# A change to a kernel

A Trainium2 kernel in raw Bass. Each change is traced through the code before it is run; then its result is given, and at the end why.

## The inputs

From the reference program:

~~~python
D_MODEL = 1024
BATCH = 1
SEQ = 256
DEPTH = 1
D_MIX = D_MODEL
ATT_WIDTH = D_MIX // 2
POOL_WIDTH = D_MIX - ATT_WIDTH
HEAD_DIM = 64
N_HEADS = ATT_WIDTH // HEAD_DIM
IDX_HEADS = 4
IDX_DIM = 64
IDX_ROPE_DIM = 32
INDEX_TOPK = 256
POOL_WINDOWS = (2, 4, 8, 16)
N_POOL_GROUPS = len(POOL_WINDOWS)
POOL_CH = POOL_WIDTH // N_POOL_GROUPS
D_FF = 2816
ROPE_THETA = 10000.0
NORM_EPS = 1e-6
Q_BLOCK = 128
IN_SPLITS = (ATT_WIDTH, ATT_WIDTH, ATT_WIDTH, IDX_HEADS * IDX_DIM, IDX_DIM, IDX_HEADS, POOL_WIDTH)
IN_COLS = sum(IN_SPLITS)
CHUNK = 128
A_WIDTH = D_MODEL
A_HEADS = 8
A_HEAD_DIM = A_WIDTH // A_HEADS
B_WIDTH = D_MODEL
B_GROUPS = 16
B_GROUP_DIM = B_WIDTH // B_GROUPS
CONV_WIDTH = 3
D_FF_2 = ((8 * D_MODEL // 3 + 127) // 128) * 128
N_IN = 2 * A_WIDTH + 3 * B_WIDTH + 2 * D_MODEL
EPS = 1e-6
_drawn_inputs = setup_inputs
def setup_inputs(seed=0):
    out = dict(first_inputs(seed))
    for name, value in second_inputs(seed + 1).items():
        if name != "x":
            out[name + "_2"] = value
    return out
def setup_inputs(seed=0):
    import zlib
    import numpy as np
    out = dict(_drawn_inputs(seed))
    spreads = {}
    factors = {'ffn1_norm': 2.995,
     'q_norm': 8.0,
     'k_norm': 8.0,
     'ffn2_norm': 6.077,
     'sgu_norm_2': 36.528,
     'sgu_b_2': 33.128,
     'ffn2_norm_2': 29.32,
     'pool_scale': 3.932,
     'ffn1_norm_2': 8.0,
     'mix_norm_2': 4.77}
    for name, (base, spread) in spreads.items():
        noise = np.random.default_rng([zlib.crc32(name.encode()), seed]).standard_normal(out[name].shape)
        drawn = base * np.exp(spread * noise) if base else spread * noise
        out[name] = __import__('jax').numpy.asarray(drawn.astype(out[name].dtype))
    for name, factor in factors.items():
        out[name] = (out[name] * factor).astype(out[name].dtype)
    return out
~~~

## The kernel

This version passes the check below. Parts that the changes do not touch are left out, as marked.

~~~python
from contextlib import ExitStack
import numpy as np
import concourse.bass as bass
from concourse import mybir
F32 = mybir.dt.float32
F32R = mybir.dt.float32r
BF16 = mybir.dt.bfloat16
ALU = mybir.AluOpType
ACT = mybir.ActivationFunctionType
AX = mybir.AxisListType
P = 128
D = 1024
S = 256
KC = D // P
TT = S // P
FF = 2816
FC = FF // P
HEADS, HD = 8, 64
ATT = HEADS * HD
# ... lines 20 to 24 left out
EPS = 1e-6
SGU_HEADS = 8
CONV = 3
BW = 1024
# ... lines 29 to 33 left out
TOK_K = BW // 512
# ... lines 35 to 45 left out
COLS = {"ffn1": 0, "mix": 8, "ffn2": 16, "ffn1_2": 24, "mix_2": 32, "ffn2_2": 40, "final": 48, "sgu": 56,
# ... lines 47 to 51 left out
UNSEL, NEG, MASKED = -3.0e38, -2.0e38, -1.0e30
def build(nc, stream, x_in, cols_in, rows_in, const_in, sgu_w_in, pool_w_in, out):
    ctx = ExitStack()
    with ctx:
        def sb(name, shape, dt=F32):
            return ctx.enter_context(nc.sbuf_tensor(name, shape, dt))
        def sem(name):
            return ctx.enter_context(nc.semaphore(name))
# ... lines 60 to 65 left out
        x_sq = sb("x_sq", [P, KC, S])
# ... lines 67 to 71 left out
        r_col = sb("r_col", [P, TT])
        r_col16 = sb("r_col16", [P, TT])
        cols = sb("cols", [P, NCOLS])
        rows = sb("rows", [P, 2 * HD + SGU_HEADS * P])
# ... lines 76 to 79 left out
        zeros = sb("zeros", [P, 512], BF16)
        spare = sb("spare", [P, 1])
        end_tile = sb("end_tile", [P, 4, TT])
# ... lines 83 to 91 stand in the diff
        mix_hi, mix_lo = mix_hl[:, :, 0, :], mix_hl[:, :, 1, :]
        ya_hi, ya_lo = ya_hl[:, :, 0, :], ya_hl[:, :, 1, :]
        yb_hi, yb_lo = yb_hl[:, :, 0, :], yb_hl[:, :, 1, :]
        q_tok = sb("q_tok", [P, 2 * TT, ATT])
        qk_a = sb("qk_a", [P, 2 * TT, ATT])
        qk_b = x_sq[:].rearrange("p (a b) s -> p a (b s)", b=2)
        v_tok = sb("v_tok", [P, TT, D])
        u_tok = v_tok[:, :, ATT:2 * ATT]
        qk_ss = sb("qk_ss", [P, 2 * TT * HEADS])
        qk_ms = sb("qk_ms", [P, 2 * TT * HEADS])
# ... lines 102 to 107 stand in the diff
        idx_w = sb("idx_w", [P, TT, IH])
        idx_t = tmp[:].rearrange("p a s -> p (a s)")[:, 0:4 * TT * (IH + 2) * IROT // 2].rearrange(
# ... lines 110 to 118 stand in the diff
        kT = q_tok[:, 2:4, :].rearrange("p a (b s) -> p (a b) s", b=2)
        logit = qk_a[:, 0:2, :].rearrange("p a (t s) -> p a t s", t=TT)
        prob = qk_a[:, 2:4, :].rearrange("p a (t s) -> p a t s", t=TT)
        neg1 = sb("neg1", [P, HEADS, TT])
        psums = sb("psums", [P, HEADS, TT])
        rsum = sb("rsum", [P, HEADS, TT])
# ... lines 125 to 128 left out
        gb_low, gb_s = hid_b[:, 0, :], y_b[:, 0, :]
        conv_in = sb("conv_in", [P, S + 2])
        sg = x_sq
        u_s = qk_a[:].rearrange("p a (b s) -> p (a b) s", b=2)
        gates, sig, branch, y_sum = (q_tok[:, n, :] for n in range(4))
        merged = tmp[:, 0, :]
        pair = [ctx.enter_context(nc.psum_tensor(f"pair{i}", [P, 2, 512], F32)) for i in range(4)]
        bank = [pair[i // 2][:, i % 2, :] for i in range(8)]
# ... lines 137 to 145 left out
        w_used = sem("w_used")
# ... lines 147 to 154 left out
        tables_made = sem("tables_made")
# ... lines 156 to 166 left out
        r_col_done = sem("r_col_done")
# ... lines 168 to 171 left out
        hid_done = sem("hid_done")
        hid_hi_done = sem("hid_hi_done")
        hid_split = sem("hid_split")
# ... lines 175 to 181 stand in the diff
        qk_normed = sem("qk_normed")
        qk_cos = sem("qk_cos")
        qk_sin = sem("qk_sin")
        qk_roped = sem("qk_roped")
# ... lines 186 to 190 left out
        u_copied = sem("u_copied")
        idx_dots = sem("idx_dots")
        rel_done = sem("rel_done")
        score_sum = sem("score_sum")
# ... lines 195 to 201 stand in the diff
        pool_mean_copied = sem("pool_mean_copied")
        pool_out = sem("pool_out")
        mix_hi_done = sem("mix_hi_done")
# ... lines 205 to 254 left out
        def _(sp):
# ... lines 256 to 272 left out
            for c in range(4):
                sp.wait_ge(out_ready, c + 1)
                sp.dma_start(out[:, 2 * c:2 * c + 2, :], x_sq[:, 2 * c:2 * c + 2, :]).then_inc(stored, 16)
            sp.wait_ge(stored, 64)
        @block.gpsimd
        def _(pool):
# ... lines 279 to 281 left out
            def add_squares(p):
                for k in range(1, KC):
# ... lines 284 to 286 left out
                    nc.gpsimd.tensor_tensor(x_sq[:, 0, :], x_sq[:, 0, :], x_sq[:, k, :], ALU.add).then_inc(x_sq_added, 1)
            def hidden_lo(e):
                for f in range(FC):
                    pool.wait_ge(hid_hi_done, FC * e + f + 1)
                    nc.gpsimd.tensor_tensor(hid_lo[:, f, :], hid_b[:, f % 2, :], hid_hi[:, f, :].bitcast(F32),
# ... lines 292 to 301 left out
            h = HD // 2
            for a in range(2):
                for t in range(TT):
                    gain = rows[:, a * HD:(a + 1) * HD]
                    nc.gpsimd.tensor_tensor(rope_c[:, a, t, :], gain, cos[:, t, :], ALU.mult)
# ... lines 307 to 353 stand in the diff
            hidden_lo(2)
            add_squares(4)
# ... lines 356 to 374 left out
            for m in range(KC):
                pool.wait_ge(mix_hi_done, 4 + HEADS + m + 1)
# ... lines 377 to 380 left out
        def _(act):
            def split(n, i=0, per=0):
                if n >= BLOCKS:
                    return
                slot = n % RING
                act.wait_ge(arrived[slot], 16 * (n // RING + 1) + 16 * (per // RING) * i)
                if n >= RING:
                    act.wait_ge(w_used, n - RING + 1 + per * i)
                nc.scalar.activation(w_hi[:, slot, :], w_raw[:, slot, :], ACT.Copy).then_inc(w_hi_done, 1)
            def square(p, k):
                nc.scalar.activation(x_sq[:, k, :], x[:, k, :], ACT.Square).then_inc(x_sq_done, 1)
            def input_hi(p, k):
                g = COLS[PHASE_GAIN[p]] + k
                nc.scalar.activation(x_hi[:, k, :], x[:, k, :], ACT.Identity, scale=cols[:, g:g + 1]).then_inc(x_hi_done, 1)
            def gained(k):
                g = COLS["final"] + k
                nc.scalar.activation(x[:, k, :], x[:, k, :], ACT.Identity, scale=cols[:, g:g + 1]).then_inc(x_gained, 1)
# ... lines 398 to 423 left out
            def rms_root(p):
                act.wait_ge(ms_done, p + 1)
                nc.scalar.activation(root[:], ms[:], ACT.Sqrt).then_inc(root_done, 1)
            def ffn(e, n0, p):
# ... lines 428 to 430 left out
                def fetch(f, j, i=0):
                    act.wait_ge(w_used, n0 + 2 * f + 2 + 8 * i)
                    nc.scalar.activation(low_s[:], pair[j][:, :, S:2 * S], ACT.Copy).then_inc(low_copied, 1)
# ... lines 434 to 440 left out
                def step(f, i=0):
                    fetch(f - 2, f % 4, i)
                    hidden(f - 3, i)
                    split(n0 + 2 * f + 2, i, 8)
                    gate(4 * i + (f - 2))
                    split(n0 + 2 * f + 3, i, 8)
# ... lines 447 to 475 left out
                if p == 5:
                    act.wait_ge(spare_set, 1)
                    nc.scalar.activation(spare[:], zeros[:, 0:1], ACT.Sqrt).then_inc(spare_set, 1)
# ... lines 479 to 484 left out
            def attention_mixer(n0, p):
                for b in range(3, 6):
                    split(n0 + b)
                rms_root(p)
                for b in range(6, 10):
                    split(n0 + b)
                act.wait_ge(r_col_done, 1)
                def tokens_out(dst, src, used, done):
# ... lines 493 to 502 stand in the diff
                act.wait_ge(w_used, n0 + 11)
                q_w = IH * ID
                for t in range(TT):
                    src, r = bank[t], r_col[:, t:t + 1]
                    nc.scalar.activation(idx_tok[:, t, 0:q_w + ID], src[:, 0:q_w + ID], ACT.Identity, scale=r)
# ... lines 508 to 534 stand in the diff
                    nc.scalar.activation(pool_in[:, g, :], bank[2 + g // 2][:, (g % 2) * S:(g % 2 + 1) * S],
                                         ACT.Copy).then_inc(pool_mean_copied, 1)
                split(n0 + 20)
                for g in range(4):
                    act.wait_ge(pool_out, g // 2 + 1)
                    nc.scalar.activation(mix_hi[:, PAIRS + g, :], bank[2 + g // 2][:, (g % 2) * S:(g % 2 + 1) * S],
                                         ACT.Identity, scale=cols[:, COLS["pool"] + g:COLS["pool"] + g + 1]
# ... lines 542 to 544 left out
                tokens_out([v_tok[:, 0, 0:ATT], v_tok[:, 1, 0:ATT]], [bank[4][:, :], bank[5][:, :]], 19, v_copied)
# ... lines 546 to 551 left out
                for s in range(1, HEADS + 4):
                    if s >= 4:
                        hd = s - 4
                        lo = hd % 2 * HD
# ... lines 556 to 565 left out
                    if s <= HEADS:
# ... lines 567 to 570 left out
                        for t in range(TT):
                            n = (t + 1) * P
                            nc.scalar.activation(prob[:, hd % 2, t, 0:n], logit[:, hd % 2, t, 0:n], ACT.Exp,
                                                 bias=neg1[:, hd, t:t + 1], scale=-1.0,
# ... lines 575 to 577 left out
            def gated_mixer(n0, p):
# ... lines 579 to 583 left out
                act.wait_ge(r_col_done, 2)
                for g in range(2):
                    act.wait_ge(w_used, n0 + 4 * g + 4)
                    for t in range(TT):
                        nc.scalar.activation(v_tok[:, t, g * 512:(g + 1) * 512], bank[4 + 2 * g + t][:, :],
                                             ACT.Gelu_apprx_tanh, scale=r_col[:, t:t + 1]).then_inc(v_gelu, 1)
# ... lines 590 to 592 left out
                for t in range(TT):
                    nc.scalar.activation(qk_a[:, 2 * t:2 * t + 2, :].rearrange("p a c -> p (a c)"), v_tok[:, t, :],
                                         ACT.Square, accum_out=v_ss[:, 0, t:t + 1]).then_inc(v_sq, 1)
                def high_gate_b(m):
                    act.wait_ge(w_used, n0 + 8 + 3 * m + 3)
                    nc.scalar.activation(gb_low, bank[4 * (m % 2) + 2][:, S:2 * S], ACT.Copy).then_inc(gb_copied, 1)
                def first_tap(m):
                    act.wait_ge(conv_read, m + 1)
                    nc.scalar.activation(conv_a, conv_in[:, 0:S], ACT.Identity,
                                         scale=cols[:, COLS["conv"] + m:COLS["conv"] + m + 1]).then_inc(tap_done, 1)
# ... lines 603 to 605 left out
                for m in range(KC):
# ... lines 607 to 612 left out
                    act.wait_ge(w_used, b + 2)
                    nc.scalar.activation(low_s[:], pair[2 * (m % 2)][:, :, S:2 * S], ACT.Copy).then_inc(cx_copied, 1)
# ... lines 615 to 617 left out
                    if m == 0:
                        act.wait_ge(v_ms_done, 1)
                        nc.scalar.activation(v_ss[:, 2, :], v_ss[:, 1, :], ACT.Sqrt).then_inc(v_root_done, 1)
# ... lines 621 to 651 left out
                for m in range(KC):
# ... lines 653 to 655 left out
                    act.wait_ge(w_used, b + 2)
                    nc.scalar.activation(low_s[:], pair[j][:, :, S:2 * S], ACT.Copy).then_inc(gates_copied, 1)
# ... lines 658 to 661 left out
                    act.wait_ge(w_used, b + 4)
                    nc.scalar.activation(hid_b[:], pair[j + 1][:, :, S:2 * S], ACT.Copy).then_inc(y_copied, 1)
# ... lines 664 to 687 left out
            nc.scalar.activation(end_root, end_ms, ACT.Sqrt).then_inc(root_done, 1)
        @block.vector
        def _(dve):
            steps = [0]
            def step(ins):
                steps[0] += 1
                ins.then_inc(dve_step, 1)
                dve.wait_ge(dve_step, steps[0])
            def split(n, i=0, per=0):
                if n >= BLOCKS:
                    return
                slot = n % RING
                dve.wait_ge(w_hi_done, n + 1 + per * i)
                nc.vector.tensor_tensor(w_lo[:, slot, :], w_raw[:, slot, :], w_hi[:, slot, :].bitcast(F32),
                                        ALU.subtract).then_inc(w_split, 1)
# ... lines 703 to 707 left out
            def residual(p):
                for c in range(4):
                    if c < 3:
                        dve.wait_ge(acc_done, 3 * (p // 3) + c + 1)
                    else:
                        dve.wait_ge(w_used, START[p + 1])
                    two = x[:, 2 * c:2 * c + 2, :].rearrange("p a s -> p (a s)")
                    nc.vector.tensor_tensor(two, bank[c][:, :], two, ALU.add).then_inc(x_new, 1)
# ... lines 716 to 721 left out
            def inv_root(ms_ap, root_ap, nt, r):
                step(nc.vector.reciprocal(r, root_ap))
                step(nc.vector.scalar_tensor_tensor(nt, ms_ap, -0.5, r, ALU.mult, ALU.mult))
                step(nc.vector.tensor_tensor(nt, nt, r, ALU.mult))
                return nc.vector.scalar_tensor_tensor(r, nt, 1.5, r, ALU.add, ALU.mult)
            def mean_square(p):
                dve.wait_ge(sumsq_done, p + 1)
                nc.vector.tensor_scalar(ms[:], bank[STAT[p]][:, 0:S], 1.0 / D, EPS, ALU.mult, ALU.add).then_inc(ms_done, 1)
            def inverse_root(p):
                dve.wait_ge(root_done, p + 1)
                inv_root(ms[:], root[:], newton[:], rstd[:]).then_inc(rstd_done, 1)
# ... lines 733 to 736 left out
            def token_scales(n):
# ... lines 738 to 741 left out
                nc.vector.tensor_scalar(r_col16[:], r_col[:], IH ** -0.5 * ID ** -0.5, None,
                                        ALU.mult).then_inc(r_col_done, 1)
            def ffn(e, n0, p):
# ... lines 745 to 749 left out
                def add(f, j, reused=True):
# ... lines 751 to 753 left out
                    nc.vector.tensor_tensor(sum_s, pair[j][:, :, 0:S], low_s[:], ALU.add).then_inc(parts_added, 1)
                    dve.wait_ge(parts_added, FC * e + 1 + f)
                    nc.vector.tensor_tensor(gate_s, gate_s, rstd[:], ALU.mult).then_inc(gate_scaled, 1)
                def product(f, slot, reused=True):
# ... lines 758 to 760 left out
                    nc.vector.tensor_tensor(hid_b[:, slot, :], silu, up_s, ALU.mult).then_inc(hid_done, 1)
                def step(f, i=0):
                    add(4 * i + (f - 2), f % 4)
                    split(n0 + 2 * f + 2, i, 8)
                    product(4 * i + (f - 2), f % 2)
                    split(n0 + 2 * f + 3, i, 8)
# ... lines 767 to 783 left out
                def output(m):
                    if DOWN_ENDS[m]:
                        dve.wait_ge(w_used, n0 + UP_B + DOWN_LAST[m] + 1)
                    else:
                        dve.wait_ge(down_done, (KC - 2) * e + m + 1 - sum(DOWN_ENDS[:m]))
                    y_s = y_b[:, m % 2, :]
                    nc.vector.tensor_reduce(y_s, bank[m % 4].rearrange("p (a s) -> p s a", a=2), AX.X,
                                            ALU.add).then_inc(down_read, 1)
# ... lines 792 to 794 left out
                    nc.vector.tensor_tensor(x[:, m, :], x[:, m, :], y_s, ALU.add).then_inc(x_new, 1)
# ... lines 796 to 804 left out
                    input_lo(p + 1, KC - 1)
            def attention_mixer(n0, p):
# ... lines 807 to 817 stand in the diff
                x1, x2 = heads[:, :, :, 0:h], heads[:, :, :, h:IROT]
                shape = [P, TT, IH + 2, h]
                cos = const[:, C_ICOS:C_ICOS + TT * h].rearrange("p (t d) -> p t d", t=TT).unsqueeze(2).to_broadcast(shape)
                sin = const[:, C_ISIN:C_ISIN + TT * h].rearrange("p (t d) -> p t d", t=TT).unsqueeze(2).to_broadcast(shape)
                t1, t2, t3, t4 = (idx_t[:, n] for n in range(4))
                nc.vector.tensor_tensor(t1, x1, cos, ALU.mult)
                nc.vector.tensor_tensor(t2, x2, sin, ALU.mult)
                nc.vector.tensor_tensor(t3, x2, cos, ALU.mult)
# ... lines 826 to 871 stand in the diff
                    nc.vector.scalar_tensor_tensor(mix_lo[:, PAIRS + g, :],
                                                   bank[2 + g // 2][:, (g % 2) * S:(g % 2 + 1) * S],
                                                   cols[:, COLS["pool"] + g:COLS["pool"] + g + 1],
# ... lines 875 to 890 stand in the diff
                    if s <= HEADS:
                        hd = s - 1
                        dve.wait_ge(logits_done, hd + 1)
# ... lines 894 to 900 stand in the diff
                        lo = hd % 2 * HD
                        dve.wait_ge(mix_hi_done, 4 + hd + 1)
                        nc.vector.tensor_tensor(mix_lo[lo:lo + HD, hd // 2, :], bank[7][lo:lo + HD, 0:S],
                                                mix_hi[lo:lo + HD, hd // 2, :].bitcast(F32),
                                                ALU.subtract).then_inc(mix_split, 1)
                    if 2 <= s <= HEADS + 1:
                        hd = s - 2
                        dve.wait_ge(exp_done, 2 * hd + 2)
                        step(nc.vector.reciprocal(rsum[:, hd, :], psums[:, hd, :]))
# ... lines 910 to 916 left out
            def gated_mixer(n0, p):
# ... lines 918 to 933 left out
                def other_taps(m):
                    dve.wait_ge(tap_done, m + 1)
                    for k in (1, 2):
                        if k == 2:
                            dve.wait_ge(conv_mid, 2 * m + 1)
                        nc.vector.scalar_tensor_tensor(conv_a, conv_in[:, k:S + k], tap(m, k), conv_a, ALU.mult,
                                                       ALU.add).then_inc(conv_mid, 1)
                def add_gate_b(m):
                    dve.wait_ge(gb_copied, m + 1)
                    nc.vector.tensor_tensor(gb_s, bank[4 * (m % 2) + 2][:, 0:S], gb_low, ALU.add).then_inc(gb_added, 1)
# ... lines 944 to 949 left out
                for m in range(KC):
# ... lines 951 to 960 left out
                    if m == 0:
                        dve.wait_ge(v_sq, 2)
                        nc.vector.tensor_scalar(v_ss[:, 1, :], v_ss[:, 0, :], 1.0 / D, EPS, ALU.mult,
                                                ALU.add).then_inc(v_ms_done, 1)
# ... lines 965 to 967 left out
                    nc.vector.tensor_tensor(tmp[:, 0:2, :], pair[2 * (m % 2)][:, :, 0:S], low_s[:], ALU.add).then_inc(cx_added, 1)
# ... lines 969 to 980 left out
                def u_scale(m):
                    dve.wait_ge(w_used, n0 + 32 + m + 1)
# ... lines 983 to 995 left out
                for m in range(KC):
                    nc.vector.scalar_tensor_tensor(
# ... lines 998 to 1000 left out
                        ALU.mult, ALU.add).then_inc(sg_done, 1)
# ... lines 1002 to 1017 left out
                for m in range(KC):
# ... lines 1019 to 1024 left out
                    nc.vector.tensor_tensor(gates.rearrange("p (g s) -> p g s", g=2), pair[j][:, :, 0:S], low_s[:],
                                            ALU.add).then_inc(gates_added, 1)
                    dve.wait_ge(gates_added, m + 1)
                    nc.vector.tensor_tensor(gates.rearrange("p (g s) -> p g s", g=2),
                                            gates.rearrange("p (g s) -> p g s", g=2),
                                            rstd[:].unsqueeze(1).to_broadcast([P, 2, S]), ALU.mult).then_inc(gates_scaled, 1)
# ... lines 1031 to 1033 left out
                    nc.vector.tensor_tensor(y_sum.rearrange("p (g s) -> p g s", g=2), pair[j + 1][:, :, 0:S], hid_b[:],
                                            ALU.add).then_inc(y_added, 1)
# ... lines 1036 to 1039 left out
                    if m:
                        dve.wait_ge(mix_split, 4 + HEADS + m)
                    nc.vector.tensor_tensor(merged, branch[:, 0:S], branch[:, S:2 * S], ALU.add).then_inc(merged_done, 1)
# ... lines 1043 to 1066 left out
            nc.vector.tensor_scalar(end_ms, bank[4][:, 0:TT], 1.0 / D, EPS, ALU.mult, ALU.add).then_inc(ms_done, 1)
# ... lines 1068 to 1079 left out
        def _(pe):
# ... lines 1081 to 1087 left out
            def wide_block(n, dst, b_hl, i=0, per=0):
# ... lines 1089 to 1093 left out
                last.then_inc(w_used, 1)
            def feature_block(n, dst, b_hi, b_lo, i=0, per=0, p=None, ready=None):
# ... lines 1096 to 1104 left out
                last.then_inc(w_used, 1)
            def token_block(n, b, per_block, width, dst, p=None):
                slot = n % RING
                pe.wait_ge(w_split, n + 1)
                for kk in range(min(per_block, KC - b * per_block)):
                    k = b * per_block + kk
                    if p is not None:
                        pe.wait_ge(x_split, 8 * p + k + 1)
                    for t in range(TT):
                        tok, w = slice(t * P, (t + 1) * P), slice(kk * width, (kk + 1) * width)
                        last = three(dst[t][:, 0:width], x_hi[:, k, tok], x_lo[:, k, tok], w_hi[:, slot, w],
                                     w_lo[:, slot, w], k == 0, k == KC - 1)
                last.then_inc(w_used, 1)
            def chunk_block(n, b_hi, b_lo, i=0, per=0, first=False, part=range(KC)):
                slot = n % RING
                pe.wait_ge(w_split, n + 1 + per * i)
                for m in part:
                    w = slice(m * P, (m + 1) * P)
                    last = three(acc(m), w_hi[:, slot, w], w_lo[:, slot, w], b_hi, b_lo, first and m % 2 == 0, False)
                    if m == KC - 1:
                        last.then_inc(w_used, 1)
            def last_chunk(n, b_hi, b_lo):
# ... lines 1127 to 1133 left out
                last.then_inc(w_used, 1)
# ... lines 1135 to 1143 left out
            def ffn(e, n0, p):
                if p == 0:
                    pe.wait_ge(half_split, 2)
                for k in range(KC):
# ... lines 1148 to 1151 left out
                    for c in range(2):
                        slot = (n0 + c) % RING
                        last = both(bank[4 + c][:, :], w_hi[:, slot, w], w_lo[:, slot, w], x_hl[:, k, :, :], k == 0, k == KC - 1)
                        if k == KC - 1:
                            last.then_inc(w_used, 1)
# ... lines 1157 to 1172 left out
                for m in range(KC):
# ... lines 1174 to 1179 left out
                    for k in range(FC):
                        tile = FC * m + k
                        n, w = n0 + UP_B + tile // KC, slice(tile % KC * P, (tile % KC + 1) * P)
# ... lines 1183 to 1188 left out
                        if tile % KC == KC - 1:
                            last.then_inc(w_used, 1)
                        elif k == FC - 1:
                            last.then_inc(down_done, 1)
            def attention_mixer(n0, p):
                for b in range(4):
                    token_block(n0 + b, b, TOK_K, 512, (bank[4], bank[5]), p)
                sum_squares(p)
                for b in range(4):
                    if b == 2:
                        token_scales(p)
                    token_block(n0 + 4 + b, b, TOK_K, 512, (bank[6], bank[7]))
                for b in range(IDX_B):
                    token_block(n0 + 8 + b, b, IDX_K, IDX_W, (bank[0], bank[1]))
                pe.wait_ge(r_col_done, 1)
# ... lines 1204 to 1217 stand in the diff
                        rows_ = slice(hd % 2 * ID, hd % 2 * ID + ID)
                        n = (t + 1) * P
                        dst = bank[6 * t + hd % 2][:, hd // 2 * n:(hd // 2 + 1) * n]
# ... lines 1221 to 1226 stand in the diff
                for g in range(4):
                    for t in range(TT):
                        last = nc.tensor.matmul(bank[2 + g // 2][:, (g % 2) * S + t * P:(g % 2 + 1) * S],
                                                u_tok[:, t, g * P:(g + 1) * P], band[:, t, g, t * P:S], start=(t == 0),
# ... lines 1231 to 1233 left out
                token_block(n0 + 16, 1, TOK_K, 512, (bank[4], bank[5]))
# ... lines 1235 to 1241 left out
                for b in range(2, 4):
                    token_block(n0 + 15 + b, b, TOK_K, 512, (bank[4], bank[5]))
                pe.wait_ge(mix_split, 4)
                pe.wait_ge(rel_done, 4)
                def pooled(g, part=range(KC)):
# ... lines 1247 to 1255 stand in the diff
                            last = nc.tensor.transpose(dst, qk_b[:, 2 * a + t, c * P:(c + 1) * P], ident)
                        if c % 2:
                            last.then_inc(qk_T, 1)
                pooled(1)
                pe.wait_ge(qk_T_copied, 4)
                for s in range(HEADS + 3):
                    if s < HEADS:
                        rows_ = slice(s % 2 * HD, s % 2 * HD + HD)
# ... lines 1264 to 1271 left out
                    if s >= 3:
# ... lines 1273 to 1276 left out
                        pair = slice(hd // 2 * P, (hd // 2 + 1) * P)
# ... lines 1278 to 1300 left out
                pe.wait_ge(mix_split, 4 + HEADS)
                last_chunk(n0 + 26, mix_hi[:, 3, :], mix_lo[:, 3, :])
            def gated_mixer(n0, p):
# ... lines 1304 to 1310 left out
                pe.wait_ge(r_col_done, 2)
# ... lines 1312 to 1345 left out
                base = 4 + HEADS
                pe.wait_ge(y_added, KC - 1)
                for c in range(KC - 1):
                    pe.wait_ge(mix_split, base + c + 1)
                    chunk_block(n0 + 72 + c, mix_hi[:, c, :], mix_lo[:, c, :], first=(c == 0))
                pe.wait_ge(mix_split, base + KC)
# ... lines 1352 to 1396 left out
def _constants():
# ... lines 1398 to 1411 left out
    for g, w in enumerate(POOLS):
        for t in range(S):
            lo = max(0, t - w + 1)
# ... lines 1415 to 1462 left out
~~~

## The check

Each version is built for the chip and then run in the instruction-level simulator with its race detector on. The run must end, and the outputs must be finite and agree with the reference within bounds. A version can fail by a data race, a semaphore race, a deadlock, NaN or inf, wrong values, a read of memory that it has not written, or a refusal by the build. The simulator fills memory that was never written with NaN and refuses most reads of bytes that still belong to an earlier tile. The race detector takes semaphore waits and drains, with what follows from them, as order. Queue order serves between TensorE's matmuls and transposes, except in the row-tile case below; on another engine it does not order a compute instruction's write after an earlier compute instruction's read, whatever the distance. It also counts as data races, when nothing orders them, two engines on one PSUM bank and 32-partition quadrant, reads included; two matmuls from different row tiles of one tiling mode into one bank and quadrant; and two Pool instructions in which different Q7 cores both read or both write the same 16 partitions, the cores being counted from each operand's start partition. A wait on an engine's compute instruction covers its earlier compute instructions. Most reads of SBUF or PSUM bytes last written under another tensor's name are refused, padding included.

## Change 1, to the kernel above

~~~diff
--- before.py
+++ after.py
@@ -83,9 +83,8 @@
         end_ms, end_root, end_nt, end_r = (end_tile[:, n, :] for n in range(4))
         tmp = sb("tmp", [P, 4, S])
         sum_s, gate_s, up_s, silu = tmp[:, 0:2, :], tmp[:, 0, :], tmp[:, 1, :], tmp[:, 2, :]
-        low_s = sb("low_s", [P, 2, S])
-        hid_b = sb("hid_b", [P, 2, S])
-        y_b = sb("y_b", [P, 2, S])
+        side = sb("side", [P, 6, S])
+        low_s, hid_b, y_b = side[:, 0:2, :], side[:, 2:4, :], side[:, 4:6, :]
         wide = sb("wide", [P, 3 * KC, 2, S], F32R)
         hid_hl, mix_hl, ya_hl, yb_hl = wide[:, 0:FC], wide[:, 0:KC], wide[:, KC:2 * KC], wide[:, 2 * KC:3 * KC]
         hid_hi, hid_lo = hid_hl[:, :, 0, :], hid_hl[:, :, 1, :]
@@ -102,6 +101,7 @@
         qk_root = sb("qk_root", [P, 2 * TT * HEADS])
         qk_nt = sb("qk_nt", [P, 2 * TT * HEADS])
         qk_r = sb("qk_r", [P, 2 * TT * HEADS])
+        qk_f = sb("qk_f", [P, 2 * TT * HEADS])
         rope_c = sb("rope_c", [P, 2, TT, HD])
         rope_s = sb("rope_s", [P, 2, TT, HD])
         idx_tok = sb("idx_tok", [P, TT, (IH + 2) * ID])
@@ -110,9 +110,9 @@
             "p (a t h d) -> p a t h d", a=4, t=TT, h=IH + 2)
         qiT = sb("qiT", [P, 2, S])
         kiT = sb("kiT", [P, S])
-        rel = x_sq[:].rearrange("p (t h) s -> p t h s", t=TT)
+        rel = (side[:, 4:6, :].rearrange("p a (b s) -> p (a b) s", b=2), side[:, 0:4, :])
         score = sb("score", [P, TT, S])
-        work = sb("work", [P, TT, S])
+        causal = sb("causal", [P, TT, S])
         top8 = sb("top8", [P, TT, 8])
         bias = sb("bias", [P, TT, S])
         qT = q_tok[:, 0:2, :].rearrange("p a (b s) -> p (a b) s", b=2)
@@ -175,7 +175,7 @@
         down_done = sem("down_done")
         down_read = sem("down_read")
         y_scaled = sem("y_scaled")
-        q_copied = sem("q_copied")
+        qk_factor = sem("qk_factor")
         qk_sq = sem("qk_sq")
         qk_ms_done = sem("qk_ms_done")
         qk_root_done = sem("qk_root_done")
@@ -195,7 +195,7 @@
         score_done = sem("score_done")
         top_found = sem("top_found")
         top_taken = sem("top_taken")
-        score_masked = sem("score_masked")
+        causal_made = sem("causal_made")
         sel_done = sem("sel_done")
         bias_done = sem("bias_done")
         pool_mean = sem("pool_mean")
@@ -307,47 +307,20 @@
                     nc.gpsimd.tensor_tensor(rope_s[:, a, t, 0:h], gain[:, h:HD], sin[:, t, 0:h], ALU.mult)
                     last = nc.gpsimd.tensor_tensor(rope_s[:, a, t, h:HD], gain[:, 0:h], sin[:, t, h:HD], ALU.mult)
                     last.then_inc(tables_made, 1)
+            nc.gpsimd.memset(score[:], 0.0).then_inc(causal_made, 1)
+            pool.wait_ge(causal_made, 1)
+            nc.gpsimd.affine_select(out=causal[:], in_=score[:], compare_op=ALU.is_ge, fill=NEG, base=0,
+                                    pattern=[[P, TT], [-1, S]], channel_multiplier=1).then_inc(causal_made, 1)
             hidden_lo(0)
             add_squares(1)
-            pool.wait_ge(tables_made, 4)
-            def heads_of(tile):
-                return tile.rearrange("p (h d) -> p h d", d=HD)
-            def cosine_terms(a):
-                for t in range(TT):
-                    nc.gpsimd.tensor_tensor(heads_of(qk_a[:, 2 * a + t, :]), heads_of(q_tok[:, 2 * a + t, :]),
-                                            rope_c[:, a, t, :].unsqueeze(1).to_broadcast([P, HEADS, HD]),
-                                            ALU.mult).then_inc(qk_cos, 1)
-            def sine_terms(a):
-                for t in range(TT):
-                    src, dst = heads_of(q_tok[:, 2 * a + t, :]), heads_of(qk_b[:, 2 * a + t, :])
-                    for lo, hi in ((0, h), (h, 0)):
-                        nc.gpsimd.tensor_tensor(dst[:, :, lo:lo + h], src[:, :, hi:hi + h],
-                                                rope_s[:, a, t, lo:lo + h].unsqueeze(1).to_broadcast([P, HEADS, h]),
-                                                ALU.mult).then_inc(qk_sin, 1)
             def terms_together(a):
                 pool.wait_ge(qk_sin, 4 * (a + 1))
                 pool.wait_ge(qk_cos, 2 * (a + 1))
                 for t in range(TT):
                     nc.gpsimd.tensor_tensor(qk_b[:, 2 * a + t, :], qk_b[:, 2 * a + t, :], qk_a[:, 2 * a + t, :],
                                             ALU.add).then_inc(qk_roped, 1)
-            pool.wait_ge(qk_normed, 1)
-            cosine_terms(0)
-            for t in range(TT):
-                n = (t + 1) * P
-                pool.wait_ge(score_done, t + 1)
-                nc.gpsimd.affine_select(out=work[:, t, 0:n], in_=score[:, t, 0:n], compare_op=ALU.is_ge, fill=NEG,
-                                        base=t * P, pattern=[[-1, n]], channel_multiplier=1).then_inc(score_masked, 1)
-            sine_terms(0)
             terms_together(0)
-            pool.wait_ge(qk_normed, 2)
-            cosine_terms(1)
-            sine_terms(1)
             terms_together(1)
-            for t in range(TT):
-                n = (t + 1) * P
-                pool.wait_ge(sel_done, t + 1)
-                nc.gpsimd.affine_select(out=bias[:, t, 0:n], in_=score[:, t, 0:n], compare_op=ALU.is_ge, fill=MASKED,
-                                        base=t * P, pattern=[[-1, n]], channel_multiplier=1).then_inc(bias_done, 1)
             add_squares(2)
             hidden_lo(1)
             add_squares(3)
@@ -493,10 +466,15 @@
                     act.wait_ge(w_used, n0 + used)
                     for t in range(TT):
                         nc.scalar.activation(dst[t], src[t], ACT.Identity, scale=r_col[:, t:t + 1]).then_inc(done, 1)
-                tokens_out([q_tok[:, 0, :], q_tok[:, 1, :]], [bank[4][:, :], bank[5][:, :]], 4, q_copied)
+                def token_squares(a):
+                    act.wait_ge(w_used, n0 + 4 * a + 4)
+                    for t in range(TT):
+                        nc.scalar.activation(q_tok[:, 2 * a + t, :], bank[4 + 2 * a + t][:, :], ACT.Square,
+                                             scale=r_col[:, t:t + 1]).then_inc(qk_sq, 1)
+                token_squares(0)
                 split(n0 + 10)
+                token_squares(1)
                 split(n0 + 11)
-                tokens_out([q_tok[:, 2, :], q_tok[:, 3, :]], [bank[6][:, :], bank[7][:, :]], 8, q_copied)
                 split(n0 + 12)
                 split(n0 + 13)
                 split(n0 + 14)
@@ -508,27 +486,23 @@
                     nc.scalar.activation(idx_tok[:, t, q_w + ID:q_w + 2 * ID], src[:, q_w:q_w + ID], ACT.Identity, scale=r)
                     nc.scalar.activation(idx_w[:, t, :], src[:, q_w + ID:IDX_W], ACT.Identity,
                                          scale=r_col16[:, t:t + 1]).then_inc(idx_copied, 1)
-                for a in range(2):
-                    act.wait_ge(q_copied, 2 * a + 2)
-                    nc.scalar.activation(qk_a[:, 2 * a:2 * a + 2, :], q_tok[:, 2 * a:2 * a + 2, :],
-                                         ACT.Square).then_inc(qk_sq, 1)
+                act.wait_ge(qk_ms_done, 1)
+                nc.scalar.activation(qk_root[:], qk_ms[:], ACT.Sqrt).then_inc(qk_root_done, 1)
                 split(n0 + 15)
-                split(n0 + 16)
                 act.wait_ge(idx_T, 1)
                 nc.scalar.activation(qiT[:].rearrange("p c s -> p (c s)"), bank[6][:, :], ACT.Copy).then_inc(idx_T_copied, 1)
                 nc.scalar.activation(kiT[:], bank[7][:, 0:S], ACT.Copy).then_inc(idx_T_copied, 1)
+                split(n0 + 16)
                 split(n0 + 17)
-                act.wait_ge(qk_ms_done, 1)
-                nc.scalar.activation(qk_root[:], qk_ms[:], ACT.Sqrt).then_inc(qk_root_done, 1)
-                split(n0 + 18)
-                tokens_out([u_tok[:, 0, :], u_tok[:, 1, :]], [bank[2][:, :], bank[3][:, :]], 15, u_copied)
                 act.wait_ge(idx_dots, 1)
                 for t in range(TT):
                     n = (t + 1) * P
                     for odd in range(2):
-                        nc.scalar.activation(rel[:, t, odd::2, 0:n],
+                        nc.scalar.activation(rel[t][:, odd::2, :],
                                              bank[6 * t + odd][:, 0:2 * n].rearrange("p (h s) -> p h s", h=2),
                                              ACT.Relu).then_inc(rel_done, 1)
+                tokens_out([u_tok[:, 0, :], u_tok[:, 1, :]], [bank[2][:, :], bank[3][:, :]], 15, u_copied)
+                split(n0 + 18)
                 split(n0 + 19)
                 for g in range(4):
                     act.wait_ge(pool_mean, g // 2 + 1)
@@ -807,11 +781,39 @@
                 for b in range(3, 6):
                     split(n0 + b)
                 rms(p)
-                for b in range(6, 10):
-                    split(n0 + b)
+                split(n0 + 6)
+                split(n0 + 7)
+                def heads_of(tile):
+                    return tile.rearrange("p (h d) -> p h d", d=HD)
+                def rotation_terms(a):
+                    dve.wait_ge(w_used, n0 + 4 * a + 4)
+                    h = HD // 2
+                    for t in range(TT):
+                        src, dst = heads_of(bank[4 + 2 * a + t]), heads_of(qk_b[:, 2 * a + t, :])
+                        nc.vector.tensor_tensor(heads_of(qk_a[:, 2 * a + t, :]), src,
+                                                rope_c[:, a, t, :].unsqueeze(1).to_broadcast([P, HEADS, HD]),
+                                                ALU.mult).then_inc(qk_cos, 1)
+                        for lo, hi in ((0, h), (h, 0)):
+                            nc.vector.tensor_tensor(dst[:, :, lo:lo + h], src[:, :, hi:hi + h],
+                                                    rope_s[:, a, t, lo:lo + h].unsqueeze(1).to_broadcast([P, HEADS, h]),
+                                                    ALU.mult).then_inc(qk_sin, 1)
+                def token_square_sums(a):
+                    dve.wait_ge(qk_sq, 2 * a + 2)
+                    step(nc.vector.tensor_reduce(qk_ss[:, 16 * a:16 * a + 16],
+                                                 q_tok[:, 2 * a:2 * a + 2, :].rearrange("p t (h d) -> p (t h) d", d=HD),
+                                                 AX.X, ALU.add))
+                dve.wait_ge(tables_made, 4)
+                rotation_terms(0)
+                split(n0 + 8)
+                split(n0 + 9)
                 token_scales(1)
-                for b in range(10, 15):
-                    split(n0 + b)
+                split(n0 + 10)
+                rotation_terms(1)
+                split(n0 + 11)
+                split(n0 + 12)
+                token_square_sums(0)
+                token_square_sums(1)
+                nc.vector.tensor_scalar(qk_ms[:], qk_ss[:], 1.0 / HD, EPS, ALU.mult, ALU.add).then_inc(qk_ms_done, 1)
                 dve.wait_ge(idx_copied, 2)
                 heads = idx_tok[:].rearrange("p t (h d) -> p t h d", d=ID)
                 h = IROT // 2
@@ -826,46 +828,51 @@
                 step(nc.vector.tensor_tensor(t4, x1, sin, ALU.mult))
                 nc.vector.tensor_tensor(x1, t1, t2, ALU.subtract).then_inc(idx_roped, 1)
                 nc.vector.tensor_tensor(x2, t3, t4, ALU.add).then_inc(idx_roped, 1)
+                split(n0 + 13)
+                split(n0 + 14)
+                dve.wait_ge(qk_root_done, 1)
+                step(inv_root(qk_ms[:], qk_root[:], qk_nt[:], qk_r[:]))
+                for t in range(TT):
+                    q_f, k_f = slice(t * HEADS, (t + 1) * HEADS), slice((TT + t) * HEADS, (TT + t + 1) * HEADS)
+                    nc.vector.tensor_scalar(qk_f[:, q_f], qk_r[:, q_f], r_col[:, t:t + 1], -HD ** -0.5, ALU.mult,
+                                            ALU.mult).then_inc(qk_factor, 1)
+                    nc.vector.tensor_scalar(qk_f[:, k_f], qk_r[:, k_f], r_col[:, t:t + 1], None, ALU.mult).then_inc(qk_factor, 1)
+                dve.wait_ge(qk_factor, 2 * TT)
+                dve.wait_ge(qk_roped, 4)
+                heads = qk_b[:, 2:4, :].rearrange("p t (h d) -> p (t h) d", d=HD)
+                nc.vector.tensor_tensor(heads, heads, qk_f[:, 16:32].unsqueeze(2).to_broadcast([P, 16, HD]),
+                                        ALU.mult).then_inc(qk_normed, 1)
                 split(n0 + 15)
                 split(n0 + 16)
-                for a in range(2):
-                    dve.wait_ge(qk_sq, a + 1)
-                    step(nc.vector.tensor_reduce(qk_ss[:, 16 * a:16 * a + 16],
-                                                 qk_a[:, 2 * a:2 * a + 2, :].rearrange("p t (h d) -> p (t h) d", d=HD),
-                                                 AX.X, ALU.add))
-                nc.vector.tensor_scalar(qk_ms[:], qk_ss[:], 1.0 / HD, EPS, ALU.mult, ALU.add).then_inc(qk_ms_done, 1)
-                split(n0 + 17)
-                dve.wait_ge(qk_root_done, 1)
-                step(inv_root(qk_ms[:], qk_root[:], qk_nt[:], qk_r[:]))
-                for a in range(2):
-                    heads = q_tok[:, 2 * a:2 * a + 2, :].rearrange("p t (h d) -> p (t h) d", d=HD)
-                    nc.vector.tensor_tensor(heads, heads, qk_r[:, 16 * a:16 * a + 16].unsqueeze(2).to_broadcast([P, 16, HD]),
-                                            ALU.mult).then_inc(qk_normed, 1)
+                dve.wait_ge(causal_made, 2)
                 for hd in range(IH):
                     for t in range(TT):
                         n = (t + 1) * P
                         dst, w = score[:, t, 0:n], idx_w[:, t, hd:hd + 1]
                         if hd == 0:
                             dve.wait_ge(rel_done, 2 * t + 2)
-                            last = nc.vector.tensor_scalar(dst, rel[:, t, hd, 0:n], w, None, ALU.mult)
+                            last = nc.vector.scalar_tensor_tensor(dst, rel[t][:, hd, :], w, causal[:, t, 0:n], ALU.mult, ALU.add)
                         else:
                             dve.wait_ge(score_sum, TT * hd + t - 1)
-                            last = nc.vector.scalar_tensor_tensor(dst, rel[:, t, hd, 0:n], w, dst, ALU.mult, ALU.add)
+                            last = nc.vector.scalar_tensor_tensor(dst, rel[t][:, hd, :], w, dst, ALU.mult, ALU.add)
                         last.then_inc(score_done if hd == IH - 1 else score_sum, 1)
-                split(n0 + 18)
+                split(n0 + 17)
                 def top_round(r):
                     for t in range(TT):
                         if r:
                             dve.wait_ge(top_taken, TT * (r - 1) + t + 1)
                         else:
-                            dve.wait_ge(score_masked, t + 1)
-                        nc.vector.max(top8[:, t, :], work[:, t, 0:(t + 1) * P]).then_inc(top_found, 1)
+                            dve.wait_ge(score_done, t + 1)
+                        nc.vector.max(top8[:, t, :], score[:, t, 0:(t + 1) * P]).then_inc(top_found, 1)
                     for t in range(TT):
                         dve.wait_ge(top_found, TT * r + t + 1)
-                        nc.vector.match_replace(work[:, t, 0:(t + 1) * P], top8[:, t, :], work[:, t, 0:(t + 1) * P],
+                        nc.vector.match_replace(score[:, t, 0:(t + 1) * P], top8[:, t, :], score[:, t, 0:(t + 1) * P],
                                                 UNSEL).then_inc(top_taken, 1)
-                for r in range(4):
-                    top_round(r)
+                top_round(0)
+                top_round(1)
+                split(n0 + 18)
+                top_round(2)
+                top_round(3)
                 split(n0 + 19)
                 for g in range(4):
                     dve.wait_ge(mix_hi_done, 2 * (g // 2) + 2)
@@ -875,16 +882,20 @@
                                                    mix_hi[:, PAIRS + g, :].bitcast(F32), ALU.mult,
                                                    ALU.subtract).then_inc(mix_split, 1)
                 top_round(4)
+                top_round(5)
                 split(n0 + 20)
-                top_round(5)
                 top_round(6)
-                split(n0 + 21)
                 top_round(7)
                 for t in range(TT):
                     dve.wait_ge(top_taken, TOPK // 8 * TT - 1 + t)
-                    nc.vector.tensor_scalar(score[:, t, 0:(t + 1) * P], work[:, t, 0:(t + 1) * P], UNSEL, MASKED,
+                    nc.vector.tensor_scalar(bias[:, t, 0:(t + 1) * P], score[:, t, 0:(t + 1) * P], UNSEL, MASKED,
                                             ALU.not_equal, ALU.mult).then_inc(sel_done, 1)
-                for b in range(22, 24):
+                for t in range(TT):
+                    dve.wait_ge(sel_done, t + 1)
+                    own = slice(t * P, (t + 1) * P)
+                    nc.vector.scalar_tensor_tensor(bias[:, t, own], causal[:, t, own], MASKED, bias[:, t, own], ALU.max,
+                                                   ALU.min).then_inc(bias_done, 1)
+                for b in range(21, 24):
                     split(n0 + b)
                 dve.wait_ge(bias_done, 2)
                 for s in range(1, HEADS + 4):
@@ -894,7 +905,8 @@
                         for t in range(TT):
                             n = (t + 1) * P
                             nc.vector.tensor_tensor_reduce(logit[:, hd % 2, t, 0:n], bank[4 + hd % 2][:, t * P:t * P + n],
-                                                           bias[:, t, 0:n], -HD ** -0.5, -MASKED, ALU.add, ALU.min,
+                                                           bias[:, t, 0:n], qk_f[:, t * HEADS + hd:t * HEADS + hd + 1],
+                                                           -MASKED, ALU.add, ALU.min,
                                                            neg1[:, hd, t:t + 1]).then_inc(logits_read, 1)
                     if s >= 4:
                         hd = s - 4
@@ -1204,14 +1216,14 @@
                 for b in range(2):
                     token_block(n0 + 11 + b, b, TOK_K, 512, (bank[2], bank[3]))
                 pe.wait_ge(idx_roped, 2)
-                pe.wait_ge(q_copied, 4)
+                pe.wait_ge(qk_sq, 4)
+                pe.wait_ge(qk_sin, 8)
                 for c in range(3):
                     for t in range(TT):
                         dst = bank[6 + c // 2][:, (c % 2) * S + t * P:(c % 2) * S + (t + 1) * P]
                         last = nc.tensor.transpose(dst, idx_tok[:, t, c * P:(c + 1) * P], ident)
                 last.then_inc(idx_T, 1)
-                for b in range(2, 4):
-                    token_block(n0 + 11 + b, b, TOK_K, 512, (bank[2], bank[3]))
+                token_block(n0 + 13, 2, TOK_K, 512, (bank[2], bank[3]))
                 pe.wait_ge(idx_T_copied, 2)
                 for t in range(TT):
                     for hd in range(IH):
@@ -1221,6 +1233,7 @@
                         last = nc.tensor.matmul(dst, qiT[rows_, hd // 2, t * P:(t + 1) * P], kiT[rows_, 0:n], start=True,
                                                 stop=True, skip_group_check=True)
                 last.then_inc(idx_dots, 1)
+                token_block(n0 + 14, 3, TOK_K, 512, (bank[2], bank[3]))
                 token_block(n0 + 15, 0, TOK_K, 512, (bank[4], bank[5]))
                 band = const[:, C_BAND:].rearrange("p (t g s) -> p t g s", t=TT, g=4)
                 pe.wait_ge(u_copied, 2)
@@ -1247,9 +1260,11 @@
                     chunk_block(n0 + 19 + g, mix_hi[:, PAIRS + g, :], mix_lo[:, PAIRS + g, :], first=(g == 0), part=part)
                 pooled(0)
                 for a in range(2):
-                    pe.wait_ge(qk_roped, 2 * a + 2)
                     if a:
+                        pe.wait_ge(qk_normed, 1)
                         pe.wait_ge(v_copied, 2)
+                    else:
+                        pe.wait_ge(qk_roped, 2)
                     for c in range(PAIRS):
                         for t in range(TT):
                             dst = bank[(6, 7, 4, 5)[2 * a + c // 2]][:, (c % 2) * S + t * P:(c % 2) * S + (t + 1) * P]
~~~

### Trace

1. The hunks, in order.
- `low_s`, `hid_b`, `y_b` become slices 0:2, 2:4, 4:6 of one tensor `side` [P,6,S].
- `qk_f` [P,32] is added.
- `rel` moves from `x_sq` to a pair of views of `side`. `work` gives way to `causal`.
- Semaphores: `q_copied` becomes `qk_factor`, and `score_masked` becomes `causal_made`.
- Pool: makes `causal` at the start; loses the cosine and sine terms and both late `affine_select` loops; keeps `terms_together`.
- ACT: `token_squares(a)` reads banks 4,5 or 6,7 and writes `q_tok`. The root, split and u-copy steps are reordered.
- DVE: `rotation_terms(a)` reads banks 4,5 or 6,7 and writes `qk_a`, `qk_b`. It gains factors, k scaling, scores seeded with `causal`, top rounds in `score`, and an own-block bias. The logit scale becomes a `qk_f` column.
- PE: waits on `qk_sq` 4 and `qk_sin` 8 before the transposes; block `n0 + 14` moves behind the dots; the `a` loop waits on `qk_roped` 2 or `qk_normed` 1.

2. `side` and `rel`. `rel[0]` is slices 4:6 read as [P,4,128], and `rel[1]` is slices 0:4 as [P,4,256]. `rel[t][:, odd::2, :]` is [P,2,n], matching the PSUM source `"p (h s) -> p h s"` with h=2. Could ffn 0 still be reading these bytes? ACT writes them after `idx_dots`, which follows `idx_roped` from DVE, behind all of DVE's ffn reads. Pool's reads of `hid_b` feed `hid_lo`; the PE waits for that data are in omitted ffn lines. Four heads of each t are written before `rel_done` reaches 2 or 4, so the score loop's `rel_done, 2 * t + 2` covers them.

3. `causal`. Pool zeroes `score`, waits for 1, then selects with value p + 128t − s. For t=0, p=5, column 5 gives 0 and is kept as 0; column 6 gives −1 and takes NEG. For t=1, column 128+p is the last kept. DVE waits on `causal_made` 2 before writing `score`, which also orders that write after Pool's read. Hd 0 then computes rel·w + causal, so masked columns sit near −2e38, above UNSEL −3e38 and finite.

4. `rotation_terms(0)` against earlier users of `x_sq`. `qk_b` is `x_sq`, read by Pool's `add_squares(1)` and PE's `sum_squares`. DVE has already run `rms(p)`; its body is omitted, but `mean_square` waits on `sumsq_done`, which follows the PE reads and the sums. `tables_made, 4` covers `rope_c` and `rope_s`. Each `tensor_tensor` has one PSUM input (`src`) and one SBUF table, which the VectorE rule permits.

5. Banks 4 and 5: who reads them at once? DVE reads both in `rotation_terms(0)` after `w_used` n0+4. ACT reads both in `token_squares(0)`, also after n0+4. ACT has stood at `act.wait_ge(r_col_done, 1)` first. DVE issues `token_scales(1)`, whose last instruction increments `r_col_done`, after `rotation_terms(0)`. A wait on an engine's compute instruction covers its earlier compute instructions, so all six DVE reads end before ACT's first. Ordered.

6. Banks 6 and 7: does the same protection reach a=1? DVE's order is `token_scales(1)`, `split(n0 + 10)`, `rotation_terms(1)`, `split(n0 + 11)`. ACT's order is `r_col_done` 1, `token_squares(0)`, `split(n0 + 10)`, `token_squares(1)`, `split(n0 + 11)`.
- `r_col_done` 1 now comes before `rotation_terms(1)`, so it orders nothing about it.
- `rotation_terms(1)` waits `w_used` n0+8 and reads bank 6 three times (t=0), then bank 7 three times.
- `token_squares(1)` waits the same `w_used` n0+8 and reads bank 6, then bank 7.

7. Can the splits order them? DVE's `split(n0 + 10)` waits `w_hi_done` n0+11, raised by ACT's `split(n0 + 10)`, which precedes `token_squares(1)`. It therefore says ACT has passed `token_squares(0)` only. ACT's `split(n0 + 10)` waits `arrived[slot]` and `w_used` n0+11−RING, neither of which needs `rotation_terms(1)`. The first later link from ACT to DVE is `split(n0 + 11)` waiting on ACT's split, or `qk_sq` 4; both follow the DVE reads. The first link from DVE back to ACT after the rotation is through later weight blocks or `qk_ms_done`, both behind `token_squares(1)`. No path exists in either direction.

8. Does a read against a read count? Both engines cover all 128 partitions, hence every quadrant of banks 6 and 7. The Trainium skill's PSUM page lists ScalarE-read with VectorE-read on one bank and quadrant among the measured collisions, and the check counts reads too. The SBUF destinations are disjoint (`q_tok[:, 2:4]` against `qk_a`, `qk_b`), so the conflict is the bank alone. Both engines start from the same `w_used` value, so overlap is likely as well as permitted.

9. Deadlock. DVE's `split(n0 + 8)` now waits behind `rotation_terms(0)`, needing `w_used` n0+4; blocks 0 to 3 need only splits 0 to 3, issued earlier. `rotation_terms(1)` needs block n0+7, whose split is done. `token_square_sums(1)` needs `qk_sq` 4, which ACT supplies before `split(n0 + 11)`; DVE's splits 11 and 12 wait on ACT splits that come later than those squares without depending on the sums. `qk_ms_done`, `qk_root_done`, `qk_roped` 4 and `qk_normed` 1 chain forward without a cycle. Pool reaches `qk_sin` 8 and `qk_cos` 4, which the two rotations supply (four sine and two cosine increments each).

10. PSUM reuse. The index transposes into banks 6,7 wait `qk_sq` 4 and `qk_sin` 8, covering both sets of readers; each bank's cosine read precedes the last sine read. Block 15 into banks 4,5 follows those waits on PE. Moving block 14 into banks 2,3 behind the dots leaves banks 0,1,6,7 alone, and the u copy still waits for `w_used` n0+15.

11. Values and operands. `qk_f` holds 32 columns: q columns carry r·r_col·(−1/8), k columns r·r_col. RoPE is linear, so late scaling is equivalent; squares use scale `r_col`, so EPS applies as before. Masked bias −1e30 times a negative factor stays large and positive, which Exp with scale −1 turns to 0. The own-block step takes max(causal, MASKED): 0 or −1e30, then min with the chosen bias. `tensor_tensor_reduce` now receives a [P,1] column where an immediate stood; the Trainium skill allows [P,1] scalars on VectorE generally, though it does not name this instruction.

12. Weighing. Steps 6 to 8 give a conflict present on every schedule: ACT and DVE read banks 6 and 7 with no semaphore path between them, while the pair on banks 4 and 5 is ordered only through `r_col_done`. The scalar operand of the reduce is a smaller doubt about the build. The forecast is a data race, reported at `rotation_terms(1)` against `token_squares(1)`.

Verdict before the run: it fails with a data race (chance of passing: 6 in 100).

### Result

The version failed with a data race.

~~~text
PsumBankConflict: PSUM bank conflict (core 0): DVE READ(pair3) and the earlier Activation READ(pair3) both use PSUM bank 6, partitions 0-31, and nothing orders them: the earlier instruction is Activation instruction #186 and engine DVE is only synchronized with Activation instructions through #185.
Prior Instruction I-893 : ACT Activation wait:S[w_used]>=74 out=[dt.float32@q_tok_set+1024:[[2048, 128], [1, 512]]] in=[dt.float32@pair3_set:[[1024, 128], [1, 512]], 0, dt.float32@r_col_set:[[2, 128], [1, 1]], 0] func=ActivationFunctionType.Square  update:S[qk_sq]++1
Current Instruction I-2742 : DVE TensorTensor wait:S[w_used]>=74 out=[dt.float32@qk_a_set+1024:[[2048, 128], [1, 512]]] in=[dt.float32@pair3_set:[[1024, 128], [1, 512]], dt.float32@rope_c_set+128:[[256, 128], [0, 8], [1, 64]]] op=AluOpType.mult  update:S[qk_cos]++1
~~~

## Trying a fix

Steps 6 to 8 found it. I-893 is the first square of `token_squares(1)` and I-2742 the first cosine product of `rotation_terms(1)`; both start at `w_used` 74, and DVE's order stops at Activation #185. ACT must wait for DVE's last sine product before squaring.

~~~diff
--- before.py
+++ after.py
@@ -469,4 +469,5 @@
                 def token_squares(a):
                     act.wait_ge(w_used, n0 + 4 * a + 4)
+                    act.wait_ge(qk_sin, 4 * a + 4)
                     for t in range(TT):
                         nc.scalar.activation(q_tok[:, 2 * a + t, :], bank[4 + 2 * a + t][:, :], ACT.Square,
~~~

Each `rotation_terms(a)` raises `qk_sin` four times, and its last increment follows every DVE read of its two banks, so counts 4 and 8 order both pairs. No cycle appears: DVE's `rotation_terms(1)` needs only ACT's `split(n0 + 10)`, which precedes the new wait, and weight blocks split earlier. The remaining risk is a later fault that the stop hid, such as left-out readers of `side` or the column scale of `tensor_tensor_reduce`; a pass is more likely. Chance of passing: 77 in 100.

The patched version passed the check.

The run confirms the patched order under the check; the patched version was not run on a chip. The patch cures the fault. It gives up an overlap: ACT's bank 6 squares also wait for DVE's bank 7 reads. At a=0 the new wait repeats the order of `r_col_done`. The try's "needs only" is too narrow: `rotation_terms(1)` also stands behind `token_scales(1)`, whose waits are left out. Its "ACT must wait" is too strict: at a=1 a wait of DVE for ACT's squares would also order the two readers.

## Why change 1 failed

Before the change ACT's `tokens_out` alone read these blocks from PSUM; Pool and DVE worked on the copy in `q_tok`. A run on a chip would be harmed if the reads overlap: that page measured ScalarE-read with VectorE-read as an error, mostly with wrong data.

The trace in hindsight. The forecast was right. Steps 6 to 8 decided it, and they hold. Step 8's "overlap is likely" is an estimate that the message does not measure. Steps 2 and 4 rest partly on left-out ffn and `rms` lines. Step 11's doubt about the [P,1] column in `tensor_tensor_reduce` is settled for the build and the simulator: the patched version keeps that line, and it passed. The same pass bears out steps 2, 3, 10 and the values in step 11 under the check only. Step 9's "need only splits 0 to 3" is too narrow: with `p` given, `token_block` also waits on `x_split`. The pass bears out its finding of no deadlock: the patched version keeps the order of ACT's splits and squares and only adds a wait, and taking a wait away brings no deadlock.

To carry over. When a change gives a second engine its own access to a PSUM result, look for a path of semaphore waits or drains between the two engines for each bank and quadrant that both touch, on each loop trip. A shared wait on the producer does not order the two readers against each other, and a wait that happens to cover trip 0 may precede trip 1.
